# A change to a kernel

A Trainium2 kernel in Tile. Each change is traced through the code before it is run; then its result is given, and at the end why.

## The inputs

From the reference program:

~~~python
D_MODEL = 1024
BATCH = 1
SEQ = 1024
DEPTH = 1
ATTN_WIDTH = D_MODEL // 2
SSM_WIDTH = D_MODEL - ATTN_WIDTH
HEAD_DIM = 64
N_Q_HEADS = ATTN_WIDTH // HEAD_DIM
N_KV_HEADS = 2
Q_PER_KV = N_Q_HEADS // N_KV_HEADS
KV_WIDTH = N_KV_HEADS * HEAD_DIM
WINDOW = 128
BLOCK = 128
SSM_GROUP = 16
N_SSM_GROUPS = SSM_WIDTH // SSM_GROUP
STATE = 64
D_FF = 4 * D_MODEL
IN_WIDTH = ATTN_WIDTH + 2 * KV_WIDTH + SSM_WIDTH
N_MOD = 6
EPS = 1e-6
NEG_INF = -1e30
DT_MIN = 1e-3
DT_MAX = 1e-1
kernel_name = "hymba_swa_s5_sqrelu_adaln"
_drawn_inputs = setup_inputs
def setup_inputs(seed: int = 0) -> dict:
    key = jax.random.key(seed)
    ks = jax.random.split(key, 32)
    f32 = jnp.float32
    def nrm(k, shape, scale):
        return jax.random.normal(k, shape, f32) * scale
    def gain(k, shape):
        return 1.0 + 0.05 * jax.random.normal(k, shape, f32)
    L, G, P, C = DEPTH, N_SSM_GROUPS, STATE, SSM_GROUP
    n_idx = jnp.arange(P, dtype=f32)[None, None, :]
    return {
        "x": nrm(ks[0], (BATCH, SEQ, D_MODEL), 1.0),
        "c": nrm(ks[1], (BATCH, D_MODEL), 1.0),
        "w_ada": nrm(ks[2], (L, D_MODEL, N_MOD * D_MODEL), 0.5 * D_MODEL ** -0.5),
        "b_ada": nrm(ks[3], (L, N_MOD * D_MODEL), 0.02),
        "pre_mix_g": gain(ks[4], (L, D_MODEL)),
        "w_in": nrm(ks[5], (L, D_MODEL, IN_WIDTH), D_MODEL ** -0.5),
        "attn_sinks": nrm(ks[6], (L, N_Q_HEADS), 0.5),
        "lam_re": -0.5 * jnp.exp(0.05 * jax.random.normal(ks[7], (L, G, P), f32)),
        "lam_im": math.pi * n_idx + 0.01 * jax.random.normal(ks[8], (L, G, P), f32),
        "log_dt": jax.random.uniform(ks[9], (L, G), f32, math.log(DT_MIN), math.log(DT_MAX)),
        "b_re": nrm(ks[10], (L, G, P, C), (2.0 * C) ** -0.5),
        "b_im": nrm(ks[11], (L, G, P, C), (2.0 * C) ** -0.5),
        "c_re": nrm(ks[12], (L, G, C, P), (2.0 * P) ** -0.5 * 4.0),
        "c_im": nrm(ks[13], (L, G, C, P), (2.0 * P) ** -0.5 * 4.0),
        "d_skip": nrm(ks[14], (L, SSM_WIDTH), 1.0),
        "w_glu": nrm(ks[15], (L, SSM_WIDTH, SSM_WIDTH), SSM_WIDTH ** -0.5),
        "b_glu": nrm(ks[16], (L, SSM_WIDTH), 0.02),
        "attn_out_g": gain(ks[17], (L, ATTN_WIDTH)),
        "ssm_out_g": gain(ks[18], (L, SSM_WIDTH)),
        "w_out": nrm(ks[19], (L, D_MODEL, D_MODEL), D_MODEL ** -0.5),
        "post_mix_g": gain(ks[20], (L, D_MODEL)),
        "pre_mlp_g": gain(ks[21], (L, D_MODEL)),
        "w_mlp_in": nrm(ks[22], (L, D_MODEL, D_FF), D_MODEL ** -0.5),
        "w_mlp_out": nrm(ks[23], (L, D_FF, D_MODEL), D_FF ** -0.5),
        "post_mlp_g": gain(ks[24], (L, D_MODEL)),
    }
def setup_inputs(seed=0):
    import zlib
    import numpy as np
    out = dict(_drawn_inputs(seed))
    spreads = {}
    factors = {'pre_mix_g': 3.466,
     'attn_sinks': 3.321,
     'lam_re': 8.0,
     'b_glu': 8.0,
     'attn_out_g': 5.806,
     'ssm_out_g': 5.423,
     'post_mix_g': 3.548,
     'pre_mlp_g': 3.499,
     'post_mlp_g': 4.282}
    for name, (base, spread) in spreads.items():
        noise = np.random.default_rng([zlib.crc32(name.encode()), seed]).standard_normal(out[name].shape)
        drawn = base * np.exp(spread * noise) if base else spread * noise
        out[name] = __import__('jax').numpy.asarray(drawn.astype(out[name].dtype))
    for name, factor in factors.items():
        out[name] = (out[name] * factor).astype(out[name].dtype)
    return out
~~~

## The kernel

This version passes the check below. Parts that the changes do not touch are left out, as marked.

~~~python
import math
from contextlib import ExitStack
import concourse.bass as bass
import concourse.tile as tile
from concourse import mybir
from concourse._compat import with_exitstack
from concourse.masks import make_identity
F32 = mybir.dt.float32
F32R = mybir.dt.float32r
BF16 = mybir.dt.bfloat16
AF = mybir.ActivationFunctionType
ALU = mybir.AluOpType
AX = mybir.AxisListType
P = 128
D = 1024
S = 1024
NT = 8
KC = 8
FF = 4096
NF = FF // P
G = 32
CI = 16
NST = 64
W = 512
EPS = 1e-6
BIG = 1e31
SLOPES = [2.0 ** (-(h + 1)) for h in range(8)]
@with_exitstack
def tile_hymba(ctx: ExitStack, tc: tile.TileContext, x, c, w_ada, b_ada, pre_mix_g, w_in,
               attn_sinks, lam_re, lam_im, log_dt, b_re, b_im, c_re, c_im, d_skip, w_glu,
               b_glu, attn_out_g, ssm_out_g, w_out, post_mix_g, pre_mlp_g, w_mlp_in,
               w_mlp_out, post_mlp_g, out):
    nc = tc.nc
    V, A, PL, T, SY = nc.vector, nc.scalar, nc.gpsimd, nc.tensor, nc.sync
    x = x[0].rearrange("(c j) d -> j c d", j=NT)
    out = out[0].rearrange("(c j) d -> j c d", j=NT)
    w_ada, w_in, w_glu, w_out = w_ada[0], w_in[0], w_glu[0], w_out[0]
    w1, w2 = w_mlp_in[0], w_mlp_out[0]
    cp = ctx.enter_context(tc.tile_pool(name="const", bufs=1))
    sp = ctx.enter_context(tc.tile_pool(name="slots", bufs=1))
    pp = ctx.enter_context(tc.tile_pool(name="psum", bufs=1, space=bass.MemoryType.PSUM))
    dp = ctx.enter_context(tc.tile_pool(name="dram", bufs=1, space=bass.MemoryType.DRAM))
    cnt = [0]
    def nm(s):
        cnt[0] += 1
        return f"{s}_{cnt[0]}"
    def ct(shape, dt, name):
        return cp.tile(shape, dt, tag=name, name=nm(name))
    def slot(tag, shape, dt, name):
        return sp.tile(shape, dt, tag=tag, name=nm(name))
    NBANK = {"A": 4, "B": 2, "C": 1, "D": 1}
    def ps(tag, name="ps"):
        return pp.tile([P, 512], F32, tag=tag, name=nm(name), bufs=NBANK[tag])
    rot = [0]
    def psR(tags, name="pr"):
        rot[0] += 1
        return ps(tags[rot[0] % len(tags)], name)
    def bc(ap, axis, n):
        a = ap.unsqueeze(axis)
        sh = list(a.shape)
        sh[axis] = n
        return a.broadcast_to(sh)
    def f32(ap):
        return ap.bitcast(F32)
    def mm3(ps, lh, ll, rh, rl, first, last):
        T.matmul(ps, lh, rh, start=first, stop=False)
        T.matmul(ps, lh, rl, start=False, stop=False)
        T.matmul(ps, ll, rh, start=False, stop=last)
    def tt(e, o, a, b, op):
        e.tensor_tensor(o, a, b, op=op)
    MUL, ADD, SUB = ALU.mult, ALU.add, ALU.subtract
# ... lines 72 to 84 left out
    def small_loads():
        vrow = S5[:, 3840:3968]
        A.dma_start(vrow[0:8], pre_mlp_g.rearrange("o (r f) -> (o r) f", f=P))
        A.dma_start(vrow[8:12], b_glu.rearrange("o (r f) -> (o r) f", f=P))
        for kv in range(2):
            A.dma_start(vrow[12:16, kv * 64:kv * 64 + 64],
                        attn_out_g[0].rearrange("(k i d) -> k i d", k=2, i=4)[kv])
        A.dma_start(vrow[16:20], ssm_out_g.rearrange("o (r f) -> (o r) f", f=P))
        A.dma_start(dsk, d_skip[0].rearrange("(g c) -> g c", c=CI))
        A.dma_start(snk, attn_sinks[0].partition_broadcast(P))
# ... lines 95 to 97 left out
    ad = {}
    def pin(ins):
        tc.keep_in_program_order(ins)
    def load_x(j):
        pin(SY.dma_start(xn[j // 4][:, j % 4, :], x[j]))
    def load_k(k):
        ad[k] = []
        for q in range(2):
            a = slot((("S0", "S1"), ("S2", "S3"), ("S6", "G2S"))[k % 3][q], [P, 4, 2, P], F32, "ad")
            for s in range(2):
                pin(SY.dma_start(a[:, :, s, :], w_ada_k[:, 4 * q:4 * q + 4, s, k, :]))
            ad[k].append(a)
    def load_wu(k):
        pin(SY.dma_start(wur[:, k % 2], w_in[k * P:(k + 1) * P, 768:1280]))
    for j in range(4):
        load_x(j)
    pin(SY.dma_start(vrow[64:112], b_ada.rearrange("o (r f) -> (o r) f", f=P)))
    pin(SY.dma_start(vrow[112:120], pre_mix_g.rearrange("o (r f) -> (o r) f", f=P)))
    load_k(0)
    for k in range(2):
# ... lines 118 to 131 left out
    vps = ps("D")
# ... lines 133 to 146 left out
    def ada_parts(srcs):
        n = 1
        for d in srcs[0].shape[1:]:
            n *= d
        ap_ = ps("D", "ada")
        for q in range(KC):
            c0 = 32 * (q % 4)
            T.matmul(ap_[c0:c0 + 32, 0:n], cact32[:, q], srcs[q], start=q < 4, stop=q >= 4)
        n_ada[0] += 1
        o = parts_ada[:, n_ada[0] % 2, 0:n]
        A.activation(o, ap_[:, 0:n], AF.Copy)
        return o, ap_[:, 2 * P:2 * P + n]
    vps = ps("C", "vps")
# ... lines 160 to 164 left out
    def rsqrt(o, i):
        PL.tensor_scalar(o, i, EPS, None, op0=ADD)
        tt(PL, o, o, nhalf[:, 0:1], ALU.pow)
# ... lines 168 to 170 left out
    def params0():
# ... lines 172 to 179 left out
        MAGIC = 12582912.0
# ... lines 181 to 194 left out
    def params1():
# ... lines 196 to 215 left out
        pps = ps("C", "pps")
# ... lines 217 to 231 left out
        for _ in range(3):
# ... lines 233 to 237 left out
            tt(V, rho, rho, rho, MUL)
    ms = ct([P, NT], F32, "ms")
    rr = ct([P, NT], F32, "rr")
    def norm_x(j):
        t = xn[j // 4][:, j % 4, :]
        A.activation(junk, t, AF.Square, scale=1.0 / 32.0, accum_out=ms[:, j:j + 1])
        rsqrt(rr[:, j:j + 1], ms[:, j:j + 1])
        if j != 2:
            V.tensor_scalar(t, t, rr[:, j:j + 1], None, op0=MUL)
        else:
            A.activation(t, t, AF.Copy, scale=rr[:, j:j + 1])
    def w_split(k):
        wr = wur[:, k % 2]
        A.activation(wuh[:, k, :], wr, AF.Copy)
        tt(PL, wul[:, k, :], wr, f32(wuh[:, k, :]), SUB)
# ... lines 253 to 258 left out
    S5 = slot("B7", [P, 4096], F32, "s5")
    braw = S5[:, 0:1024].rearrange("p (v g c) -> p v g c", v=2, g=G)
    craw = S5[:, 1024:1536].rearrange("p (q n) -> p q n", q=4)
    def c_loads():
        for h in range(2):
            src = (c_re, c_im)[h][0]
            pin(SY.dma_start(craw[:, :, 64 * h:64 * h + 64], src.rearrange("(q g) c n -> (g c) q n", q=4)))
    bb = S5[:, 2048:3072].rearrange("p (v g c) -> p v g c", v=2, g=G)
    pw = slot("PW", [P, 2, 8, G], F32, "pw")
# ... lines 268 to 282 left out
    def b_loads():
        for h in range(2):
            src = (b_re, b_im)[h][0]
            pin(SY.dma_start(braw[64 * h:64 * h + 64, 0], src.rearrange("g p c -> p g c")))
    def params2():
        A.activation(braw[0:64, 1], braw[64:128, 0], AF.Copy, scale=-1.0)
# ... lines 289 to 299 left out
    def vecs2():
        small_loads()
        vps = ps("C", "vps")
        T.transpose(vps[:, 0:20], S5[0:20, 3840:3968], ident[0:20, 0:20])
        V.tensor_copy(vt[:, 64:84], vps[:, 0:20])
# ... lines 305 to 315 left out
        fps = ps("C", "fps")
# ... lines 317 to 325 left out
    def u_step(j, k):
        if k == 0:
            ups[j] = ps("A", "u")
        h, o = j // 4, (j % 4) * P
        mm3(ups[j], hh[h][:, k, o:o + P], hl[h][:, k, o:o + P], wuh[:, k, :], wul[:, k, :],
            k == 0, k == KC - 1)
    def h_step(k, h):
        tp = ps("B", "xt")
        for jj in range(4):
            T.transpose(tp[:, jj * P:(jj + 1) * P], xn[h][:, jj, k * P:(k + 1) * P], ident)
        full = hf[:, k % 2]
        A.activation(full, tp, AF.Identity, scale=G1[:, k:k + 1], bias=sh1[:, k:k + 1])
        A.activation(hh[h][:, k, :], full, AF.Copy)
        tt(V, hl[h][:, k, :], full, f32(hh[h][:, k, :]), SUB)
# ... lines 340 to 378 left out
    def ada_acc(s, acc, raws):
        for q in range(KC):
            ab = slot(raws[q % len(raws)], [P, D], F32, "adm")
            pin(SY.dma_start(ab, w_ada_v[q, :, s * D:(s + 1) * D]))
            if q == 0:
                V.tensor_scalar(acc, ab, cact[:, 0:1], None, op0=MUL)
            else:
                V.scalar_tensor_tensor(acc, ab, cact[:, q:q + 1], acc, op0=MUL, op1=ADD)
            yield
    def mods2():
        for s in (3, 4):
            acc = slot("G1S", [P, D], F32, "macc")
            yield from ada_acc(s, acc, ("S3", "S6", "S7"))
            mp = ps("D", "mp")
            for k in range(KC):
                T.matmul(mp[:, k:k + 1], acc[:, k * P:(k + 1) * P], ones[:, 0:1], start=True, stop=True)
            if s == 3:
                tt(V, sh2, mp[:, 0:KC], bT[:, 24:32], ADD)
            else:
                tt(V, G2, mp[:, 0:KC], bsc[:, 1], ADD)
                tt(V, G2, G2, g_mlp, MUL)
            yield
    gd5 = dp.tile([P, D], F32, name="gate5")
    g1 = {}
    def gate_end(s, acc, gain, tag):
        brow = slot(tag, [1, D], F32, "brow")
        SY.dma_start(brow, b_ada[:, s * D:(s + 1) * D])
        tt(V, acc[0:1], acc[0:1], brow, ADD)
        gb = slot(tag, [P, D], F32, "gb")
        SY.dma_start(gb, gain[0].partition_broadcast(P))
        g = acc if s == 2 else gb
        for h in range(2):
            gp = ps("D", "gp")
            sl = slice(h * 512, h * 512 + 512)
            T.matmul(gp, ones, acc[:, sl], start=True, stop=True)
            tt(V, g[:, sl], gp, gb[:, sl], MUL)
        if s == 5:
            SY.dma_start(gd5, g)
    def gates():
        for s, gain in ((5, post_mlp_g), (2, post_mix_g)):
            acc = slot("G1S", [P, D], F32, "macc")
            yield from ada_acc(s, acc, ("S3", "S7"))
            if s == 5:
                gate_end(s, acc, gain, "S7")
                yield
        g1[0] = acc
    bg = mods2()
    def bg_steps(n):
        for _ in range(n):
            next(bg, None)
    for k in range(KC):
        h_step(k, 1)
        if k % 2 == 0:
            f_group(4 + k // 2)
        bg_steps(2)
    usb = slot("B8", [P, G, 8, CI], F32, "usb")
    for j in range(8):
        if j >= 4:
            for k in range(KC):
                u_step(j, k)
            bg_steps(1)
        A.activation(usb[:, :, 7 - j, :], ups[j].rearrange("p (g c) -> p g c", g=G), AF.Copy)
    U = slot("B9", [P, G, P], F32, "U")
    for qg in range(8):
# ... lines 443 to 445 left out
        A.activation(U[:, 4 * qg:4 * qg + 4].rearrange("p g n -> p (g n)"), tp, AF.Copy)
    cs = slot("G2S", [P, 2, G, 16], F32, "cs")
    R = slot("JK", [P, 512], F32, "R")
    V.tensor_copy(cs[:, 0, :, 0], par[:, 4])
# ... lines 450 to 472 left out
    def cs4(v, gs):
        return cs[:, v, gs].unsqueeze(2).broadcast_to([P, 4, 8, 16])
    def gCd(t):
        return t.rearrange("p (g C d) -> p g C d", g=4, C=8)
    for qg in range(8):
        vp, vs = [psR("AABABAC", "vp") for _ in range(2)]
        for g in range(4):
            gg = 4 * qg + g
            for c0, c1, src in ((0, P, 128 * gg - 1),) if gg else ((0, 1, 0), (1, P, 0)):
                rhs = Uf[:, src:src + c1 - c0]
                cols = slice(g * P + c0, g * P + c1)
# ... lines 484 to 496 left out
    kT = slot("S4", [P, 8, P], F32, "kT")
    vT = slot("S6", [P, 8, P], F32, "vT")
    def scan():
        k1, k2 = m2[:, 0, 0:G], m2[:, 0, G:2 * G]
        for C in range(8):
            if C:
                y, x0 = Vs[:, C - 1, :, 15], Vs[:, C, :, 0]
                tt(V, k1, y, Bt[:, 0], MUL)
                tt(V, k2[0:64], y[64:128], Bt[64:128, 1], MUL)
                tt(V, k2[64:128], y[0:64], Bt[0:64, 1], MUL)
                tt(V, x0, x0, k1, ADD)
                tt(V, x0, x0, k2, ADD)
            blk = Vs[:, C].rearrange("p g d -> p (g d)")
            V.tensor_tensor_scan(blk, R, blk, 0.0, op0=MUL, op1=ADD)
    def tables():
        cst = S5[:, 0:1024].rearrange("p (v g c) -> p v g c", v=2, g=G)
        cps = ps("C", "cps")
        for q in range(4):
            T.transpose(cps[:, q * P:(q + 1) * P], craw[:, q, :], ident)
        V.tensor_scalar(cst[:, 0].rearrange("p g c -> p (g c)"), cps, sgn[:, 0:1], None, op0=MUL)
        A.activation(cst[0:64, 1], cst[64:128, 0], AF.Copy)
        A.activation(cst[64:128, 1], cst[0:64, 0], AF.Copy, scale=-1.0)
        Gs = slot("B6", [P, G, 8, CI], F32, "Gs")
        for qg in range(4):
            tg = S5[:, 3072:3968].rearrange("p (g s c) -> p g s c", g=8, s=7)
            gs = slice(8 * qg, 8 * qg + 8)
            shp = [P, 8, 7, CI]
            pwr = pw[:, 0, 0:7, gs].rearrange("p s g -> p g s").unsqueeze(3).broadcast_to(shp)
            pwi = pw[:, 1, 0:7, gs].rearrange("p s g -> p g s").unsqueeze(3).broadcast_to(shp)
            A.activation(Gs[:, gs, 0], cst[:, 0, gs], AF.Copy)
            tt(V, Gs[:, gs, 1:8], bc(cst[:, 0, gs], 2, 7), pwr, MUL)
            tt(V, tg, bc(cst[:, 1, gs], 2, 7), pwi, MUL)
            tt(V, Gs[:, gs, 1:8], Gs[:, gs, 1:8], tg, ADD)
        Kt = slot("B8", [CI, G, P], F32, "K")
        for b in range(2):
            kp = psR("CB", "kp")
            for r in range(4):
                for q in range(4):
                    gg = 16 * b + 4 * r + q
                    T.matmul(kp[32 * q:32 * q + CI, r * P:(r + 1) * P], bb[:, 0, gg],
                             Gs[:, gg].rearrange("p s c -> p (s c)"), start=True, stop=True)
            for q in range(4):
                A.activation(Kt[:, 16 * b + q:16 * b + 16:4], kp[32 * q:32 * q + CI].rearrange("p (r n) -> p r n", r=4),
                             AF.Copy)
        dps = psR("CB", "dps")
        T.transpose(dps[0:CI, 0:G], dsk, ident[0:G, 0:G])
        dsT = ct([CI, G], F32, "dsT")
        V.tensor_copy(dsT, dps[0:CI, 0:G])
        kd = S5[0:CI, 1536:2048].rearrange("p (g c) -> p g c", g=G)
        tt(V, kd, bc(ident[0:CI, 0:CI], 1, G), bc(dsT, 2, CI), MUL)
        tt(V, Kt[:, :, 0:CI], Kt[:, :, 0:CI], kd, ADD)
        Tt = slot("B7", [P, G, P], F32, "T")
        A.activation(Tt, bc(ident, 1, G), AF.Copy, scale=0.0)
        for s in range(8):
            j = 7 - s
            SY.dma_start(Tt[CI * s:CI * s + CI, :, CI * j:P], Kt[:, :, 0:P - CI * j])
        return Gs, Tt
    bg = gates()
    for m in [4, 5, 0, 1, 2, 3]:
        wr = slot("S0", [P, KC, P], F32, "wr")
        ws = []
        for kh in range(2):
            k4 = slice(4 * kh, 4 * kh + 4)
            if m < 4:
                for kv in range(2):
                    SY.dma_start(wr[:, k4, kv * 64:kv * 64 + 64], w_in_q[:, k4, kv, m, :])
            else:
                SY.dma_start(wr[:, k4, :], w_in_k[:, k4, m - 4, :])
            w_ = slot(("S1", "S2")[kh], [P, 2, 4, P], F32R, "wqk")
            A.activation(w_[:, 0], wr[:, k4], AF.Copy)
            tt(V, w_[:, 1], wr[:, k4], f32(w_[:, 0]), SUB)
            ws.append(w_)
        dst = (qT[:, m] if m < 4 else (kT, vT)[m - 4])
        pq = [ps("A", "pq") for _ in range(2)]
        for k in range(KC):
            w_ = ws[k // 4]
            for h in range(2):
                mm3(pq[h], w_[:, 0, k % 4], w_[:, 1, k % 4], hh[h][:, k, :], hl[h][:, k, :], k == 0, k == KC - 1)
        for h in range(2):
            o = dst.rearrange("p n (j l) -> p j n l", j=8)[:, 4 * h:4 * h + 4]
            A.activation(o, pq[h].rearrange("p (j n l) -> p j n l", j=4, n=8), AF.Copy,
                         scale=0.125 if m < 4 else 1.0)
        if m == 4:
            scan()
        elif m == 5:
            Gs, Tt = tables()
        else:
            bg_steps(6)
    bg_steps(99)
    z = slot("B8", [P, 8, W], F32, "z")
    Gw = slot("S7", [P, 2, 4, P], F32, "Gw")
    m3 = slot("S3", [P, 2, 512], F32, "m3")
    def states_out(qg):
        gs = slice(4 * qg, 4 * qg + 4)
        gw = Gw[:, qg % 2]
        SY.dma_start(gw[0:64], Gs[64:128, gs].rearrange("p g s c -> p g (s c)"))
        SY.dma_start(gw[64:128], Gs[0:64, gs].rearrange("p g s c -> p g (s c)"))
        y = Vs[:, :, gs].rearrange("p C g d -> p g C d")
        t = (m2, m3)[qg % 2]
        for v in range(2):
            tt(V, gCd(t[:, v]), y, cs4(v, gs), MUL)
        yp = psR("CD", "yp")
        for g in range(4):
            gg = 4 * qg + g
            yo = yp[:, g * P:(g + 1) * P]
            T.matmul(yo, U[:, gg, :], Tt[:, gg, :], start=True, stop=False)
            T.matmul(yo, t[:, 0, g * P:(g + 1) * P], Gs[:, gg].rearrange("p s c -> p (s c)"),
                     start=False, stop=False)
            T.matmul(yo, t[:, 1, g * P:(g + 1) * P], gw[:, g], start=False, stop=True)
        A.activation(z[:, :, 64 * qg:64 * qg + 64].rearrange("p i (g o) -> p g i o", g=4),
                     yp.rearrange("p (g i o) -> p g i o", g=4, i=8), AF.Gelu_apprx_tanh)
    zz = {}
    def z_parts(f, h):
        zh, zl = zz["zh"], zz["zl"]
        tp = psR("CD", "zt")
        for i in range(4):
            T.transpose(tp[:, i * P:(i + 1) * P], z[:, 4 * h + i, f * P:(f + 1) * P], ident)
        sl = slice(h * 512, h * 512 + 512)
        A.activation(zh[:, f, sl], tp, AF.Copy)
        tt(V, zl[:, f, sl], tp, f32(zh[:, f, sl]), SUB)
    hd = [[slot((("B2", "B3"), ("B9", "B4"))[v][h], [P, 2, 4, 512], F32R, "hd") for h in range(2)]
          for v in range(2)]
    AB = slot("B0", [P, 4, 1024], F32, "AB")
    ABf = AB.rearrange("p a b -> p (a b)")
    SB = ABf[:, 0:2064].rearrange("p (u i k) -> p u i k", u=4, i=4)
    Vd = ABf[:, 2064:3088].rearrange("p (n d) -> p n d", n=8)
    PB = slot("B1", [P, 4, 1024], F32, "PB")
    rf = ABf[:, 2064:2320].rearrange("p (h q) -> p h q", h=2)
    tmp = ABf[:, 2320:2576].rearrange("p (h q) -> p h q", h=2)
    dtab = ABf[:, 2576:2832].rearrange("p (h q) -> p h q", h=2)
    tb16 = ABf[:, 3088:3728].bitcast(BF16)
    before = ABf[:, 3728:3856]
    slI = tb16[:, 0:1024].rearrange("p (i q) -> p i q", i=8)
    dt16 = tb16[:, 1024:1280]
    sgb = slot("G2S", [P, 2, 512], F32, "sg")
    PL.iota(rf.rearrange("p h (j l) -> p h j l", j=8), [[-128, 2], [-1, 8], [-8, 16]], base=128,
            channel_multiplier=0, allow_small_or_imprecise_dtypes=True)
    for i in range(8):
        V.tensor_scalar(slI[:, i], ident, -SLOPES[i], None, op0=MUL)
    rc = ct([P, 1], F32, "rc")
    tt(V, tmp[:, 1], rf[:, 1], ident, MUL)
    V.tensor_reduce(rc, tmp[:, 1], axis=AX.X, op=ADD, negate=True)
    V.tensor_scalar(before, rf[:, 1], rc, 0.0, op0=ADD, op1=ALU.is_gt)
    V.tensor_scalar(dtab, rf, rc, None, op0=ADD)
    V.tensor_scalar(tmp, dtab, 0.0, None, op0=ALU.is_lt)
    V.scalar_tensor_tensor(tmp, dtab, 128.0, tmp, op0=ALU.is_ge, op1=ADD)
    V.scalar_tensor_tensor(dt16.rearrange("p (h q) -> p h q", h=2), tmp, BIG, dtab, op0=MUL, op1=ADD)
    Vt = PB[:, 3].rearrange("p (n d) -> p n d", n=8)
# ... lines 645 to 653 left out
    def unit_heads(t, u):
        return t.rearrange("p (v t i) -> p t v i", v=2, t=2)[:, u % 2]
    def scores(u):
        n, i2 = u // 2, u % 2
        k0 = 0 if n else 1
        Sb = SB[:, u % 4]
        st_ = ct([P, 2, 4], F32, f"sm{u % 4}")
        nmx, den = st_[:, 0], st_[:, 1]
        sps = [ps("A", "sc") for _ in range(2)]
        sc = [sps[e // 2][:, 256 * (e % 2) + 128 * k0:256 * (e % 2) + 256] for e in range(4)]
        prev = None
        for i in range(2):
            for t in range(2):
                for kv in range(2):
                    if t == 0:
                        ins = T.matmul(sc[2 * kv + i], slI[:, 4 * kv + 2 * i2 + i], dt16[:, 128 * k0:],
                                       start=True, stop=False)
                    else:
                        ins = T.matmul(sc[2 * kv + i], qT[64 * kv:64 * kv + 64, 2 * i2 + i, n, :],
                                       kT[64 * kv:64 * kv + 64, n - 1 + k0:n + 1, :].rearrange("p n k -> p (n k)"),
                                       start=False, stop=True)
                    if prev is not None:
                        tc.add_manual_dep(ins.ins, prev.ins.name,
                                          mybir.DependencyInfo(mybir.DependencyClass.NoSync, mybir.DependencyReason.DATA),
                                          reason="pairs of row groups")
                    prev = ins
        for kv in range(2):
            o = Sb[:, 2 * kv:2 * kv + 2, 0:P]
            if n:
                V.tensor_reduce(o, sps[kv].rearrange("p (i h k) -> p i k h", i=2, h=2), axis=AX.X, op=ALU.max)
            else:
                A.activation(o, sps[kv].rearrange("p (i k) -> p i k", i=2)[:, :, P:], AF.Copy)
        V.tensor_reduce(nmx, Sb, axis=AX.X, op=ALU.max, negate=True)
        for i in range(4):
            A.activation(Sb[:, i], Sb[:, i], AF.Exp, bias=nmx[:, i:i + 1], accum_out=den[:, i:i + 1])
        V.reciprocal(den, den)
        tt(V, Sb[:, :, 0:P], Sb[:, :, 0:P], bc(den, 2, P), MUL)
        if u + 4 < 16:
            sink(u)
    def sink(u):
        A.activation(SB[:, u % 4, :, P].rearrange("p (v i) -> p v i", v=2), unit_heads(snk, u), AF.Copy)
    def probs_t(u):
        Sb = SB[:, u % 4]
        tp = ps("B", "pt")
        for i in range(4):
            T.transpose(tp[:, i * P:(i + 1) * P], Sb[:, i, 0:P], ident)
        A.activation(PB[:, u % 3, 0:512], tp, AF.Copy)
        if u >= 2:
            e_ = u // 2 >= 8
            src = PB[:, u % 3, 0:512] if e_ else tp
            tt(PL if e_ else V, PB[:, u % 3, 512:1024].rearrange("p (i q) -> p i q", i=4),
               src.rearrange("p (i q) -> p i q", i=4), bc(before, 1, 4), MUL)
    def values(n):
        op = ps("A", "pv")
        for u in (2 * n, 2 * n + 1):
            PT = PB[:, u % 3]
            c0 = 256 * (u % 2)
            for e, vs in enumerate((Vt, Vd)[:2 if n else 1]):
                for kv in range(2):
                    T.matmul(op[64 * kv:64 * kv + 64, c0:c0 + 256], vs[:, n, 64 * kv:64 * kv + 64],
                             PT[:, 512 * e + 256 * kv:512 * e + 256 * kv + 256],
                             start=(e == 0), stop=(e == 1 or n == 0))
        ov = op.rearrange("p (i j l) -> p i j l", i=4, j=8)
        for h in range(2):
            js = slice(4 * h, 4 * h + 4)
            oh, ol = [hd[0][h][:, e].rearrange("p k (j n l) -> p k j n l", j=4, n=8)[:, :, :, n, :] for e in range(2)]
            A.activation(oh, ov[:, :, js], AF.Copy)
            tt(V, ol, ov[:, :, js], f32(oh), SUB)
        sq = sqb[:, n % 2].rearrange("p (i q) -> p i q", i=4)
        A.activation(sq.rearrange("p i q -> p (i q)"), op, AF.Square)
        tt(PL, sq[:, 0:2], sq[:, 0:2], sq[:, 2:4], ADD)
        tt(PL, ssav[:, :, n, :], sq[:, 0].rearrange("p (j l) -> p j l", j=8),
           sq[:, 1].rearrange("p (j l) -> p j l", j=8), ADD)
    w_glu_k = w_glu.rearrange("(k p) f -> p k f", p=P)
    th = slot("JK", [P, W], F32, "th")
    ssz = ct([P, NT], F32, "ssz")
    gl = {}
    def glu_w():
        gl["h"] = [slot(("S0", "S1")[i], [P, 2, W], F32R, "wgh") for i in range(2)]
        gl["l"] = [slot(("S2", "S6")[i], [P, 2, W], F32R, "wgl") for i in range(2)]
        gl["b"] = slot("PW", [1, W], F32, "bgr")
        SY.dma_start(gl["b"], b_glu)
        for i, t in enumerate(("G2S", "S3")):
            wr = slot(t, [P, 2, W], F32, "wgr")
            SY.dma_start(wr, w_glu_k[:, 2 * i:2 * i + 2, :])
            A.activation(gl["h"][i], wr, AF.Copy)
            tt(V, gl["l"][i], wr, f32(gl["h"][i]), SUB)
        gl["sg"] = slot("G2S", [P, 2, W], F32, "sg")
    def glu(j):
        gp = ps("D", "gl")
        sl = slice(j * P, j * P + P)
        zh, zl = zz["zh"], zz["zl"]
        for k in range(4):
            mm3(gp, zh[:, k, sl], zl[:, k, sl], gl["h"][k // 2][:, k % 2], gl["l"][k // 2][:, k % 2], k == 0, False)
        T.matmul(gp, ones[0:1], gl["b"], start=False, stop=True)
        A.activation(th, gp, AF.Tanh, scale=0.5)
        sg = gl["sg"][:, j % 2]
        V.scalar_tensor_tensor(sg, th, 1.0, z[:, j], op0=ADD, op1=MUL)
        A.activation(th, sg, AF.Square, scale=0.5 / 32.0, accum_out=ssz[:, j:j + 1])
    def glu_t(j):
        sg = gl["sg"][:, j % 2]
        tp = ps("C", "gt")
        for f in range(4):
            T.transpose(tp[:, f * P:(f + 1) * P], sg[:, f * P:(f + 1) * P], ident)
        o = slice((j % 4) * P, (j % 4) * P + P)
        hi, lo = [hd[1][j // 4][:, e, :, o] for e in range(2)]
        tv = tp.rearrange("p (f t) -> p f t", f=4)
        A.activation(hi, tv, AF.Copy, scale=0.5)
        V.scalar_tensor_tensor(lo, tv, 0.5, f32(hi), op0=MUL, op1=SUB)
    ra = ct([P, 16], F32, "ra")
    def rms_attn(ss):
        rp = ps("D", "rp")
        o = ra[:, 0:8]
        for j in range(NT):
            T.matmul(rp[:, j:j + 1], ss[:, j * P:(j + 1) * P], ones[:, 0:1], start=True, stop=True)
        V.tensor_scalar(o, rp[:, 0:8], 1.0 / W, EPS, op0=MUL, op1=ADD)
        tt(PL, o, o, nhalf[:, 0:8], ALU.pow)
    def rms_ssm():
        o = ra[:, 8:16]
        V.tensor_scalar(o, ssz, 1024.0 / W, EPS, op0=MUL, op1=ADD)
        tt(PL, o, o, nhalf[:, 0:8], ALU.pow)
    woh, wol, wor = {}, {}, {}
    def wout_load(v, i):
        wr = wor[v, i] = slot(("S3", "S0", "S1", "S2")[i], [P, D], F32, "wor")
        if v == 0:
            for kv in range(2):
                r0 = (kv * 4 + i) * 64
                SY.dma_start(wr[64 * kv:64 * kv + 64, :], w_out[r0:r0 + 64, :])
        else:
            SY.dma_start(wr, w_out[W + i * P:W + (i + 1) * P, :])
    def wout_hi(v, i):
        A.activation(woh[v][:, i, :], wor[v, i], AF.Copy, scale=(g_att, g_ssm)[v][:, i:i + 1])
    def wout_lo(v, i):
        return V.scalar_tensor_tensor(wol[v][:, i, :], wor[v, i], (g_att, g_ssm)[v][:, i:i + 1],
                                      f32(woh[v][:, i, :]), op0=MUL, op1=SUB)
    def wol0():
        wol[0] = slot("B5", [P, 4, D], F32R, "wol")
        for i in range(4):
            pin(wout_lo(0, i))
    def po(j, v, banks, evict):
        h, o = j // 4, (j % 4) * P
        for nh in range(2):
            sl = slice(nh * 512, nh * 512 + 512)
            p_ = psR(banks, "po")
            for i in range(4):
                T.matmul(p_, hd[v][h][:, 0, i, o:o + P], woh[v][:, i, sl], start=i == 0, stop=False)
                T.matmul(p_, hd[v][h][:, 1, i, o:o + P], woh[v][:, i, sl], start=False, stop=False)
            for i in range(4):
                T.matmul(p_, hd[v][h][:, 0, i, o:o + P], wol[v][:, i, sl], start=False, stop=i == 3)
            evict(sl, p_)
    mixd = dp.tile([NT, P, D], F32, name="mixd")
    def po_ssm(j):
        mt = slot(("S6", "G2S")[j % 2], [P, D], F32, "mixs")
        po(j, 1, "CD", lambda sl, p_: A.activation(mt[:, sl], p_, AF.Copy, scale=ra[:, 8 + j:9 + j]))
        SY.dma_start(mixd[j], mt)
    for u in range(4):
        sink(u)
    class Ordered:
        matmul = staticmethod(lambda *a, **k: pin(nc.tensor.matmul(*a, **k)))
        transpose = staticmethod(lambda *a, **k: pin(nc.tensor.transpose(*a, **k)))
    def glu_w_gate():
        glu_w()
        gate_end(2, g1[0], post_mix_g, "S3")
        wout_load(1, 0)
        zz["zh"] = slot("B6", [P, 4, S], F32R, "zh")
        zz["zl"] = slot("B7", [P, 4, S], F32R, "zl")
        for i in range(4):
            z_parts(i // 2, i % 2)
    def heads_w():
        rms_ssm()
        woh[1] = slot("B8", [P, 4, D], F32R, "woh")
        wol[1] = slot("B7", [P, 4, D], F32R, "wol")
        woh[0] = slot("B6", [P, 4, D], F32R, "woh")
        for i in range(4):
            if i:
                wout_load(1, i)
            wout_hi(1, i)
            wout_lo(1, i)
        for i in range(4):
            wout_load(0, i)
    def glus(*js):
        for j in js:
            glu(j)
            if j:
                glu_t(j - 1)
    T = Ordered
    beside = {
        6: glu_w_gate,
        7: lambda: [z_parts(i // 2, i % 2) for i in range(4, 8)],
        8: lambda: glus(0, 1),
        9: lambda: glus(2, 3),
        10: lambda: glus(4, 5),
        11: lambda: [glus(6, 7), glu_t(7), heads_w()],
        13: lambda: po_ssm(0),
        14: lambda: [[wout_hi(0, i) for i in range(4)], wol0(), po_ssm(1)],
        15: lambda: po_ssm(2),
    }
    for u in range(3):
        scores(u)
        if u < 2:
            states_out(u)
    for u in range(16):
        if u + 3 < 16:
            scores(u + 3)
        probs_t(u)
        if u < 6:
            states_out(u + 2)
        elif u in beside:
            beside[u]()
        if u % 2:
            values(u // 2)
    for j in range(3, 8):
        po_ssm(j)
    T = nc.tensor
    hp = [slot(("B0", "B2")[h], [P, 2, 4, 512], F32R, "h2") for h in range(2)]
    hs = [slot(("B1", "B9")[h], [P, 2, 2, 2, 512], F32R, "h2s") for h in range(2)]
    xs = dp.tile([NT, P, D], F32, name="xs")
    m1s = ct([P, 4, NT], F32, "m1s")
    def h2_part(j, mx_):
        h, o = j // 4, (j % 4) * P
        full = slot("S3", [P, KC, P], F32, "h2f")
        for q in range(2):
            tp = psR("BC", "x2t")
            ks = slice(4 * q, 4 * q + 4)
            for i in range(4):
                k = 4 * q + i
                T.transpose(tp[:, i * P:(i + 1) * P], mx_[:, k * P:(k + 1) * P], ident)
            for i in range(4):
                k = 4 * q + i
                if j == NT - 1 and q == 1:
                    V.tensor_scalar(full[:, k], tp[:, i * P:(i + 1) * P], G2[:, k:k + 1], sh2[:, k:k + 1],
                                    op0=MUL, op1=ADD)
                else:
                    A.activation(full[:, k], tp[:, i * P:(i + 1) * P], AF.Identity, scale=G2[:, k:k + 1],
                                 bias=sh2[:, k:k + 1])
            if q == 0:
                src = full[:, ks].rearrange("p (a b) t -> p a b t", a=2)
                hi, lo = [hs[h][:, :, e, :, o:o + P] for e in range(2)]
            else:
                src = full[:, ks]
                hi, lo = [hp[h][:, e, :, o:o + P] for e in range(2)]
            V.tensor_copy(hi, src)
            tt(V, lo, src, f32(hi), SUB)
    junk = slot("JK", [P, D], BF16, "junk")
    g1p = g1[0]
    mx = {}
    def po_attn(j):
        mx[j] = slot(("S6", "S7", "S1")[j % 3], [P, D], F32, "mix")
        SY.dma_start(mx[j], mixd[j])
        po(j, 0, "A", lambda sl, p_: V.scalar_tensor_tensor(mx[j][:, sl], p_, ra[:, j:j + 1], mx[j][:, sl],
                                                            op0=MUL, op1=ADD))
    rms_attn(ssa)
    def rsqrt2(o, i0, i1):
        PL.tensor_scalar(o, i0, i1, EPS, op0=ADD, op1=ADD)
        tt(PL, o, o, nhalf[:, 0:1], ALU.pow)
    def residual(j):
        jc = slice(j, j + 1)
        xin = slot("S4", [P, D], F32, "xin")
        SY.dma_start(xin, x[j])
        mx_ = mx[j]
        if j < NT - 1:
            A.activation(junk, mx_, AF.Square, scale=1.0 / 32.0, accum_out=m1s[:, 0, jc])
            tt(PL, mx_, mx_, g1p, MUL)
            rsqrt(m1s[:, 1, jc], m1s[:, 0, jc])
            V.scalar_tensor_tensor(xin, mx_, m1s[:, 1, jc], xin, op0=MUL, op1=ADD)
            SY.dma_start(xs[j], xin)
            A.activation(junk, xin, AF.Square, scale=1.0 / 32.0, accum_out=m1s[:, 2, jc])
            rsqrt(m1s[:, 3, jc], m1s[:, 2, jc])
            V.tensor_scalar(mx_, xin, m1s[:, 3, jc], None, op0=MUL)
            return
        hv = [slice(0, 512), slice(512, 1024)]
        mg = slot("B8", [P, 4, D], F32, "mg")[:, 0]
        for e, sl in enumerate(hv):
            A.activation(junk[:, sl], mx_[:, sl], AF.Square, scale=1.0 / 32.0, accum_out=mls[:, e:e + 1])
            tt(V, mg[:, sl], mx_[:, sl], g1p[:, sl], MUL)
        rsqrt2(m1s[:, 1, jc], mls[:, 0:1], mls[:, 1:2])
        for e, sl in enumerate(hv):
            V.scalar_tensor_tensor(xin[:, sl], mg[:, sl], m1s[:, 1, jc], xin[:, sl], op0=MUL, op1=ADD)
            A.activation(junk[:, sl], xin[:, sl], AF.Square, scale=1.0 / 32.0, accum_out=mls[:, 2 + e:3 + e])
        SY.dma_start(xs[j], xin)
        rsqrt2(m1s[:, 3, jc], mls[:, 2:3], mls[:, 3:4])
        for sl in hv:
            V.tensor_scalar(mx_[:, sl], xin[:, sl], m1s[:, 3, jc], None, op0=MUL)
    mls = ct([P, 4], F32, "mls")
    for j in range(NT):
        po_attn(j)
        if j:
            h2_part(j - 1, mx[j - 1])
        residual(j)
    NP_ = NF // 2 - 2
    NPA = NF // 2
    acct = [slot(("B3", "B4", "B5")[h], [P, 2, 4, 512], F32, "facc") for h in range(3)]
    acc = [acct[k // 2][:, k % 2] for k in range(6)]
    w1p = w1.rearrange("(k p) (c f) -> c p k f", p=P, f=2 * P)
    w1c = w1.rearrange("(k p) (c f) -> c p k f", p=P, f=P)
    w2c = w2.rearrange("(c p) (l d) -> c p l d", p=P, l=2)
    def parts(hi, lo, src):
        A.activation(hi, src, AF.Copy)
        tt(V, lo, src, f32(hi), SUB)
    ht = [slot(("B8", "B7")[i], [P, 2, 2, 2, 512], F32R, "h2t") for i in range(2)]
    hb = [hs[0][:, 0], hs[0][:, 1], hs[1][:, 1], ht[0][:, 0], ht[0][:, 1], ht[1][:, 0], ht[1][:, 1]]
    def h_operands():
        tm = [acct[i // 4][:, (i % 4) // 2, 2 * (i % 2):2 * (i % 2) + 2] for i in range(8)]
        b11, b12, b21, b22, t3, t2, t1, t4 = tm
        for i, (o, x_) in enumerate(((b11, hb[0]), (b21, hb[1]), (b22, hb[2]), (b12, hs[1][:, 0]))):
            tt((PL, PL, V, V)[i], o, f32(x_[:, 0]), f32(x_[:, 1]), ADD)
        tt(V, t3, b22, b12, SUB)
        tt(V, t2, t3, b11, ADD)
        parts(hb[5][:, 0], hb[5][:, 1], t2)
        parts(hb[6][:, 0], hb[6][:, 1], t3)
        tt(PL, t1, b22, t2, SUB)
        parts(hb[4][:, 0], hb[4][:, 1], t1)
        tt(PL, t4, b21, t2, SUB)
        parts(hb[3][:, 0], hb[3][:, 1], t4)
    RB = 6
    w1t = [slot(t, [P, 2, 2, 2, P], F32R, "w1") for t in ("S2", "S5", "S1")]
    s0 = slot("S0", [P, 4, 2 * P], F32, "w1r")
    w1r = slot("PW", [P, 4, P], F32, "w1r")
    KIND = ("A11", "Qa", "Qa'", "A12", "S3", "S2", "S1", "S4", "Qb", "Qb'", "A22")
    NB = len(KIND)
    ring = dict(made=0, free=-4, done=set())
    def block(m):
        return w1t[(m % RB) // 2][:, m % 2]
    def where(p, kind):
        return NB * (p - 1) + KIND.index(kind)
    def make(m):
        p = m // NB + 1
        kind = KIND[m % NB]
        a11, a12 = s0[:, 0:2, 0:P], s0[:, 2:4, 0:P]
        a21, a22 = s0[:, 0:2, P:2 * P], s0[:, 2:4, P:2 * P]
        if kind == "A11":
            SY.dma_start(s0, w1p[p][:, 0:4])
        if kind in ("Qa", "Qb"):
            SY.dma_start(w1r, w1c[2 * p + (kind == "Qb")][:, 4:8])
        if kind == "S3":
            tt(PL, a21, a11, a21, SUB)
        if kind == "S2":
            tt(PL, a21, a22, a21, SUB)
        if kind == "S1":
            tt(PL, a11, a21, a11, ADD)
        if kind == "S4":
            tt(PL, a12, a12, a21, SUB)
        src = {"A11": a11, "A12": a12, "S3": a21, "S2": a21, "S1": a11, "S4": a12, "A22": a22,
               "Qa": w1r[:, 0:2], "Qa'": w1r[:, 2:4], "Qb": w1r[:, 0:2], "Qb'": w1r[:, 2:4]}[kind]
        b = block(m)
        parts(b[:, 0], b[:, 1], src)
    def make_ahead():
        while ring["made"] < min(ring["free"] + RB, NB * (NPA - 1)):
            make(ring["made"])
            ring["made"] += 1
    def used(*ms):
        ring["done"].update(ms)
        while ring["free"] in ring["done"]:
            ring["free"] += 1
        make_ahead()
    ft = [slot(t, [P, 2, 512], F32, "f") for t in ("G2S", "S4", "S6", "S7")]
    tmpc = slot("JK", [P, 512], F32, "tmpc")
    def f_blocks(p):
        u_, v_ = ft[2 * (p % 2)], ft[2 * (p % 2) + 1]
        return u_[:, 0], u_[:, 1], v_[:, 0], v_[:, 1]
    def relu2(o):
        A.activation(o, o, AF.Relu)
        A.activation(o, o, AF.Square)
    PROD = {"P1": (0, "A11"), "P2": (1, "A12"), "P3": (2, "S4"), "P4": (3, "A22"), "P5": (4, "S1"),
            "P6": (5, "S2"), "P7": (6, "S3")}
    def pair_in(p):
        f11, f12, f21, f22 = f_blocks(p)
        q = {}
        tags = {"Qa1": "C"}
        for st in ("P1", "Qa0", "P2", "Qa1", "P6", "P7", "P5", "P3", "Qb0", "P4", "Qb1"):
# ... lines 1024 to 1027 left out
            if st[0] == "P":
# ... lines 1029 to 1035 left out
                ms = (m,)
            else:
                m, h = where(p, st[0:2]), int(st[2])
                for i in range(4):
# ... lines 1040 to 1042 left out
                    if i < 3:
                        yield
                ms = (m, m + 1) if h else ()
            if st == "P1":
                A.activation(f12, q[st], AF.Copy)
            elif st == "P2":
                tt(V, f11, q[into], f12, ADD)
                relu2(f11)
            elif st == "P6":
                tt(V, f21, q[st], f12, ADD)
            elif st == "P7":
                tt(V, f12, q[st], f21, ADD)
            elif st == "P5":
                tt(V, f21, q[st], f21, ADD)
                tt(V, f22, q[st], f12, ADD)
            elif st == "P3":
                tt(V, f21, q[into], f21, ADD)
                relu2(f21)
            elif st == "P4":
                tt(V, f12, q[into], f12, ADD)
                relu2(f12)
            elif st == "Qb1":
                tt(V, f22, q[st], f22, ADD)
                relu2(f22)
# ... lines 1067 to 1069 left out
    def pair_first():
# ... lines 1071 to 1073 left out
        for c_ in range(2):
            SY.dma_start(w1r, w1c[c_][:, 4:8])
            for i in range(4):
                src = s0[:, 2 * i:2 * i + 2, c_ * P:(c_ + 1) * P] if i < 2 else w1r[:, 2 * i - 4:2 * i - 2]
                parts(bl[c_][i][:, 0], bl[c_][i][:, 1], src)
        make_ahead()
        f_ = f_blocks(0)
        for h in range(2):
            for c_ in range(2):
                q = ps("A", "fi")
                for k in range(8):
                    b = bl[c_][k // 2]
                    r = [hp[h][:, e, k - 4] if k > 3 else hs[h][:, k // 2, e, k % 2] for e in range(2)]
                    mm3(q, b[:, 0, k % 2], b[:, 1, k % 2], r[0], r[1], k == 0, k == 7)
                    if k == 7:
# ... lines 1089 to 1096 left out
    def w2_load(p, name, to):
        j, l = int(name[1]) - 1, int(name[2]) - 1
        SY.dma_start(to, w2c[2 * p + j, :, l, :])
    SEQ = ((0, (0, 1)), (6, (5,)), (1, (0,)), (3, (3,)), (4, (4,)), (5, (1,)), (2, (2,)))
    NS = len(SEQ)
    def convert(n):
# ... lines 1103 to 1108 left out
        def pt(e, src):
            parts(o[:, e, 0], o[:, e, 1], src)
        if i == 0:
            pt(1, B11)
            pt(0, F11)
        elif i == 1:
            tt(PL, B12, B22, B12, SUB)
            pt(1, B12)
            tt(V, F21, F11, F21, SUB)
            pt(0, F21)
            tt(PL, B11, B12, B11, ADD)
        elif i == 2:
            pt(1, B21)
            pt(0, F12)
            tt(PL, B21, B21, B11, SUB)
            tt(PL, B12, B22, B11, SUB)
        elif i == 3:
            pt(1, B21)
            pt(0, F22)
# ... lines 1128 to 1130 left out
            w2_load(p + 1, "B11", B21)
        elif i == 4:
            pt(1, B12)
            pt(0, F11)
            w2_load(p + 1, "B22", B12)
        elif i == 5:
            pt(1, B11)
            pt(0, F21)
            w2_load(p + 1, "B12", B11)
        else:
            pt(1, B22)
            pt(0, F12)
            w2_load(p + 1, "B21", B22)
            w2b.update(B11=B21, B22=B12, B12=B11, B21=B22)
    VIA = ((0, 3), (1, 3), (5, 3), (4, 3), (6, 3), (2, 3), (3, 3))
    seen = set()
    def collect(p_, k, t, n):
        a = acc[n][:, t]
        if (n, t) not in seen:
            seen.add((n, t))
            A.activation(a, p_, AF.Copy)
        elif (k, t) in VIA:
            A.activation(tmpc, p_, AF.Copy)
            tt(PL, a, a, tmpc, ADD)
        else:
            tt(V, a, a, p_, ADD)
    def pair_out(p):
        for i, (k, into) in enumerate(SEQ):
            n = NS * p + i
            convert(n + 2)
            o = ops[n % 3]
            for t in range(4):
                q = psR("BBD", "fo")
                sl = slice(t * P, (t + 1) * P)
                mm3(q, o[:, 0, 0, sl], o[:, 0, 1, sl], o[:, 1, 0], o[:, 1, 1], True, True)
                for n_ in into:
                    collect(q, k, t, n_)
                yield
    def join(t):
        a11, u2, a12, a21, p5, u3 = [acc[n][:, t] for n in range(6)]
        tt(PL, u3, u3, u2, ADD)
        tt(V, a12, a12, u2, ADD)
        tt(V, a12, a12, p5, ADD)
        tt(PL, a21, a21, u3, ADD)
        tt(PL, u3, u3, p5, ADD)
        for j, l, o in ((t, 0, a11), (t, 1, a12), (t + 4, 0, a21), (t + 4, 1, u3)):
            res[j, l] = o
    res = {}
    m2s = ct([P, 4, NT], F32, "m2s")
    def plain(ci, fo, wo):
        p, j = ci // 2, ci % 2
        f_ = f_blocks(p)
        for h in range(2):
            sl = slice(512 * h, 512 * h + 512)
            parts(fo[0][:, sl], fo[1][:, sl], f_[2 * h + j])
            b = ("B11", "B12", "B21", "B22")[2 * j + h]
            parts(wo[0][:, sl], wo[1][:, sl], w2b[b])
            if p + 1 < NPA:
                w2_load(p + 1, b, w2b[b])
        f2s[ci] = (*fo, *wo)
    f2s = {}
    def mlp_last(cs):
# ... lines 1193 to 1195 left out
        SY.dma_start(g2p, gd5)
        for j in range(NT):
            o = j * P
            cols = [slice(0, 512), slice(512, 1024)]
            xin = slot(("S0", "S3", "S2", "S1")[j % 4], [P, D], F32, "xo")
            SY.dma_start(xin, xs[j])
            if j == NT - 1:
                cols = [slice(0, 512), slice(512, 768), slice(768, 1024)]
            for e_, sl in enumerate(cols):
# ... lines 1205 to 1212 left out
                ag = ag_[:, j % 4, sl]
                tt(V if j == NT - 1 and e_ else PL, ag, a, g2p[:, sl], MUL)
            r_ = m2s[:, 3, j:j + 1]
            if j == NT - 1:
                tt(PL, m2s[:, 0, j:j + 1], m2s[:, 0, j:j + 1], m2s[:, 1, j:j + 1], ADD)
            rsqrt2(r_, m2s[:, 0, j:j + 1], m2s[:, len(cols) - 1, j:j + 1])
# ... lines 1219 to 1221 left out
    def run(g):
        for _ in g:
            pass
# ... lines 1225 to 1227 left out
    for _ in range(16):
        next(g)
    h2_part(NT - 1, mx[NT - 1])
    w2t = [slot(t, [P, 2, 512], F32, "w2r") for t in ("S3", "G1S")]
    w2b.update(B11=w2t[0][:, 0], B12=w2t[0][:, 1], B21=w2t[1][:, 0], B22=w2t[1][:, 1])
    for b in ("B11", "B22", "B12", "B21"):
        w2_load(0, b, w2b[b])
    g1 = pair_in(1)
    for _ in range(4):
        next(g1)
    run(g)
    h_operands()
    convert(0)
    convert(1)
    for p in range(NP_):
        g = pair_in(p + 1) if p else g1
        for _ in range(4 if p else 0):
            next(g)
        for _ in pair_out(p):
# ... lines 1247 to 1250 left out
    t = hs[1][:, 0].rearrange("p a b t -> p a (b t)")
    t2_ = [slot(("S4", "G2S")[e], [P, D], F32R, "w2s") for e in range(2)]
    plain(NF - 3, (t[:, 0], t[:, 1]), t2_)
    run(pair_in(NP_ + 1))
# ... lines 1255 to 1261 left out
_INS = ['x', 'c', 'w_ada', 'b_ada', 'pre_mix_g', 'w_in', 'attn_sinks', 'lam_re', 'lam_im', 'log_dt',
        'b_re', 'b_im', 'c_re', 'c_im', 'd_skip', 'w_glu', 'b_glu', 'attn_out_g', 'ssm_out_g', 'w_out',
        'post_mix_g', 'pre_mlp_g', 'w_mlp_in', 'w_mlp_out', 'post_mlp_g']
_OUTS = [((1, 1024, 1024), 'float32')]
def kernel(**inputs):
# ... lines 1267 to 1273 left out
    for name in _INS:
        a = _np.ascontiguousarray(inputs[name])
        arrays[f"in_{name}_dram"] = a
        args.append(nc.dram_tensor(f"in_{name}_dram", a.shape, _mybir.dt.from_np(a.dtype), kind="ExternalInput").ap())
    for i, (shape, dtype) in enumerate(_OUTS):
        dt = _mybir.dt.from_np(_np.dtype(dtype))
        args.append(nc.dram_tensor(f"out_{i}_dram", shape, dt, kind="ExternalOutput").ap())
# ... lines 1281 to 1286 left out
~~~

## The check

Each version is built for the chip and then run in the instruction-level simulator with its race detector on. The run must end, and the outputs must be finite and agree with the reference within bounds. A version can fail by a data race, a semaphore race, a deadlock, NaN or inf, wrong values, a read of memory that it has not written, or a refusal by the build. The simulator fills memory that was never written with NaN and refuses most reads of bytes that still belong to an earlier tile. Tile gives a tile its slot at its first write; tiles of one tag take their slots in the order in which the code first writes them, while other ready work may be reordered; a deadlock over slots is found when the kernel is built.

## Change 1, to the kernel above

~~~diff
--- before.py
+++ after.py
@@ -576,12 +576,11 @@
             o = dst.rearrange("p n (j l) -> p j n l", j=8)[:, 4 * h:4 * h + 4]
             A.activation(o, pq[h].rearrange("p (j n l) -> p j n l", j=4, n=8), AF.Copy,
                          scale=0.125 if m < 4 else 1.0)
+        bg_steps(5)
         if m == 4:
+            Gs, Tt = tables()
+        elif m == 5:
             scan()
-        elif m == 5:
-            Gs, Tt = tables()
-        else:
-            bg_steps(6)
     bg_steps(99)
     z = slot("B8", [P, 8, W], F32, "z")
     Gw = slot("S7", [P, 2, 4, P], F32, "Gw")
@@ -786,10 +785,12 @@
     def wout_lo(v, i):
         return V.scalar_tensor_tensor(wol[v][:, i, :], wor[v, i], (g_att, g_ssm)[v][:, i:i + 1],
                                       f32(woh[v][:, i, :]), op0=MUL, op1=SUB)
-    def wol0():
+    def heads_w0():
         wol[0] = slot("B5", [P, 4, D], F32R, "wol")
         for i in range(4):
-            pin(wout_lo(0, i))
+            wout_load(0, i)
+            wout_hi(0, i)
+            wout_lo(0, i)
     def po(j, v, banks, evict):
         h, o = j // 4, (j % 4) * P
         for nh in range(2):
@@ -813,14 +814,13 @@
         transpose = staticmethod(lambda *a, **k: pin(nc.tensor.transpose(*a, **k)))
     def glu_w_gate():
         glu_w()
-        gate_end(2, g1[0], post_mix_g, "S3")
-        wout_load(1, 0)
         zz["zh"] = slot("B6", [P, 4, S], F32R, "zh")
         zz["zl"] = slot("B7", [P, 4, S], F32R, "zl")
         for i in range(4):
             z_parts(i // 2, i % 2)
     def heads_w():
         rms_ssm()
+        wout_load(1, 0)
         woh[1] = slot("B8", [P, 4, D], F32R, "woh")
         wol[1] = slot("B7", [P, 4, D], F32R, "wol")
         woh[0] = slot("B6", [P, 4, D], F32R, "woh")
@@ -829,8 +829,6 @@
                 wout_load(1, i)
             wout_hi(1, i)
             wout_lo(1, i)
-        for i in range(4):
-            wout_load(0, i)
     def glus(*js):
         for j in js:
             glu(j)
@@ -844,27 +842,25 @@
         9: lambda: glus(2, 3),
         10: lambda: glus(4, 5),
         11: lambda: [glus(6, 7), glu_t(7), heads_w()],
+        12: lambda: gate_end(2, g1[0], post_mix_g, "S0"),
         13: lambda: po_ssm(0),
-        14: lambda: [[wout_hi(0, i) for i in range(4)], wol0(), po_ssm(1)],
+        14: lambda: [heads_w0(), po_ssm(1)],
         15: lambda: po_ssm(2),
     }
     for u in range(3):
+        states_out(u)
+    for u in range(3):
         scores(u)
-        if u < 2:
-            states_out(u)
     for u in range(16):
         if u + 3 < 16:
             scores(u + 3)
         probs_t(u)
-        if u < 6:
-            states_out(u + 2)
+        if u < 5:
+            states_out(u + 3)
         elif u in beside:
             beside[u]()
         if u % 2:
             values(u // 2)
-    for j in range(3, 8):
-        po_ssm(j)
-    T = nc.tensor
     hp = [slot(("B0", "B2")[h], [P, 2, 4, 512], F32R, "h2") for h in range(2)]
     hs = [slot(("B1", "B9")[h], [P, 2, 2, 2, 512], F32R, "h2s") for h in range(2)]
     xs = dp.tile([NT, P, D], F32, name="xs")
@@ -937,9 +933,12 @@
     mls = ct([P, 4], F32, "mls")
     for j in range(NT):
         po_attn(j)
+        if j + 3 < NT:
+            po_ssm(j + 3)
         if j:
             h2_part(j - 1, mx[j - 1])
         residual(j)
+    T = nc.tensor
     NP_ = NF // 2 - 2
     NPA = NF // 2
     acct = [slot(("B3", "B4", "B5")[h], [P, 2, 4, 512], F32, "facc") for h in range(3)]
~~~

### Trace

1. The hunks in order.
 - (a) Projection loop: `bg_steps(5)` runs on every m; `tables()` moves to m == 4 and `scan()` to m == 5. Tags G1S, S3, S7 (gates), B6, B7, B8 (tables); banks C, B, D.
 - (b) `wol0` becomes `heads_w0`, which loads and splits `wor[0,i]` in turn; the vector pin goes. Tags B5, S3, S0, S1, S2.
 - (c) `glu_w_gate` loses `gate_end(2, ...)` and `wout_load(1, 0)`.
 - (d) `heads_w` gains `wout_load(1, 0)` and loses the four `wout_load(0, i)`.
 - (e) `beside[12]` runs `gate_end` on tag S0; `beside[14]` calls `heads_w0`.
 - (f) `states_out(0..2)` run before `scores(0..2)`; the loop then issues 3..7.
 - (g) `po_ssm(3..7)` move into the `po_attn` loop, and `T = nc.tensor` moves below that loop. Tags S6, G2S, S7, S1; banks A, B, C, D.

2. Hunk (a), generator counts. Does the gate work still finish? The earlier `bg = mods2()` yields 9 times for each of two s, 18 in all, and receives 16 + 4 steps, so it is exhausted. `gates()` yields 8 + 1 + 8 = 17 times; six trips of 5 give 30 steps. `g1[0] = acc` is therefore set before `bg_steps(99)`. Closed.

3. Hunk (a), tables before scan. `tables` allocates Gs in B6, Kt in B8 (after `usb`) and Tt in B7 (after `S5`). `scan` reads `R` (JK), `Vs`, `m2` and `Bt`; the definitions of `Bt`, `m2` and `Vs` are left out. If one of them were a view of `S5`, Tt would have to wait for scan's reads. Nothing printed shows that, so no finding rests here. The printed body of `tables` reads `craw`, `bb`, `pw`, `dsk` and nothing that `scan` writes.

4. Hunk (a), gate 5. `gate_end(5, ...)` is reached on the ninth `next`, in the m = 5 trip. It takes S7 for `brow` and then `gb`; `brow` is read by the add into `acc[0:1]` before `gb` needs the slot. Two `gp` tiles take D in turn, each freed by its multiply. No cycle.

5. Hunks (b), (c), (d), the S tags. S3 sequence: m3, wgr, wor[1,0], wor[0,0]. S0: wgh, wor[1,1], brow, gb, wor[0,1]. Each holder's last reader is traced before the next holder's first write: wgh ends with `glu(7)`, wor[1,1] with `wout_lo(1,1)`, and gb with the second multiply of `gate_end`. At u = 14, `wor[0,i]` is loaded before `wout_hi(0,i)` and `wout_lo(0,i)` read it. `wout_lo` reads `woh[0]`, written by `wout_hi` just before. Every wor tile is [P, 1024] fp32, 4096 bytes, the same as `wr` in S0, so no slot grows. Closed.

6. Hunk (e). Does the gate reach its reader in time? `g1p = g1[0]` is read in `residual`, traced after u = 12, and it names the same `acc` tile in G1S, next reused by `w2t`. `gp` tiles take D after glu(7) and ahead of `po_ssm(0)`. Vector multiplies read one PSUM input and one SBUF input. Closed.

7. Hunk (f). states_out covers 0, 1, 2, then u + 3 = 3..7 for u = 0..4. z_parts first runs at u = 6, after 7. Index 5 is absent from `beside`, so that trip does nothing extra. All z columns are written. Closed.

8. Hunk (g), `T`. While `Ordered` remains bound, the loop uses only `T.matmul` and `T.transpose`, and no return value of theirs is used there. `h2_part(NT - 1, ...)` later runs with `nc.tensor`. Closed as to names.

9. Hunk (g), slots. The mover writes `mt = slot(("S6", "G2S")[j % 2], ...)`, while `mx[j] = slot(("S6", "S7", "S1")[j % 3], ...)`. Both use S6, with one buffer. By hand:
 - j = 0: `mx[0]` takes S6 after mixs(2). `po_ssm(3)` takes G2S. `residual(0)` rewrites `mx[0]`.
 - j = 1: `mx[1]` takes S7. `po_ssm(4)` takes S6, since 4 % 2 = 0. Only afterwards comes `h2_part(0, mx[0])`, which reads all of `mx[0]`.
 So mixs(4) cannot get S6 until the eight transposes of `h2_part(0)` have read `mx[0]`. Can those transposes still run first?

10. The PSUM side. In `po_ssm(4)`, `po(j, 1, "CD", ...)` calls `psR` once per `nh`, on consecutive values of `rot`; with two tags, one tile falls on C and one on D. Each has one bank (`"C": 1, "D": 1`). The matmuls can fill both, because po_ssm(3) evicts to G2S. Their release needs `A.activation(mt[:, sl], p_, ...)`, the first write of mt, which waits for S6.
 `h2_part(0)` calls `psR("BC", "x2t")` twice consecutively, with no other `psR` between, so one tile falls on B and one on C, whatever the parity. Tiles of tag C are first written in code order: po's C tile, then x2t's. The x2t C tile needs the single C bank that po_ssm(4) holds.

11. The cycle: eviction of po_ssm(4)'s C tile waits for S6; S6 waits for the last transpose of `mx[0]`; four of those transposes wait for bank C; bank C waits for that eviction. Reordering among ready work cannot break it, as tag order fixes C and the release of `mx[0]` requires all its readers. The pins only tighten the order further. In the former code all `po_ssm` stores to S6 preceded `mx[0]`, so no such loop existed.

12. Remaining trips. po_ssm(5) uses G2S; po_ssm(6) at j = 3 wants S6 while `mx[3]` was just allocated there, and `mx[3]` is read by `h2_part(3)` at j = 4, so mixs(6) has its eviction behind `h2_part(2)`, which also needs C. The same trap recurs: C is held until `mx[3]` is freed, while an earlier x2t tile needs C. DRAM order for `mixd[j]` is sound in the text, the store being traced before the load.

13. Weighing: the loop of step 11 is certain on every schedule and rests on printed lines alone. It is a slot cycle, found when the kernel is built, ahead of any numeric or race check. The unseen home of `Bt` is only a possibility. The forecast is a deadlock over S6 and PSUM tag C at `po_ssm(4)` and `h2_part(0)`.

Verdict before the run: it deadlocks (chance of passing: 3 in 100).

### Result

The version deadlocked.

~~~text
DeadlockException: Deadlock detected!
Tile w2r_466_3700 (needed by I-3702, InstDMACopy from kernel.py::1098) is waiting for a slot of tag 'G1S' of pool 'slots' (bufs=1); all of that tag's slots are held by macc_180_1418.
Tile ops_458_3593 (needed by I-3603, InstActivation from kernel.py::950) is waiting for a slot of tag 'B6' of pool 'slots' (bufs=1); all of that tag's slots are held by woh_334_2673.
Tile g2p_988_8675 (needed by I-8676, InstDMACopy from kernel.py::1195) is waiting for a slot of tag 'S5' of pool 'slots' (bufs=1); all of that tag's slots are held by w1_449_3584.
Tile xo_989_8677 (needed by I-8678, InstDMACopy from kernel.py::1200) is waiting for a slot of tag 'S0' of pool 'slots' (bufs=1); all of that tag's slots are held by w1r_451_3586.
Tile mixs_384_3027 (needed by I-3041, InstActivation from kernel.py::808) is waiting for a slot of tag 'S6' of pool 'slots' (bufs=1); all of that tag's slots are held by mix_374_2925.
Tile x2t_389_3069 (needed by I-3070, InstMatmult from kernel.py::814) is waiting for a slot of tag 'C' of pool 'psum' (bufs=1); all of that tag's slots are held by po_385_3028.
Tile xin_410_3270 (needed by I-3271, InstDMACopy from kernel.py::908) is waiting for a slot of tag 'S4' of pool 'slots' (bufs=1); all of that tag's slots are held by xin_400_3175.
If the tiles on a line above must be live at the same time, raise bufs= for their tag or give some of them another tag.
  line 1280, in kernel: with _tile.TileContext(nc, schedule_with_timeline_sim=True) as tc:
~~~

## Trying a fix

Step 11 found this cycle: mixs_384 of po_ssm(4) waits for S6, held by mix_374, which is mx[0], while x2t_389 of h2_part(0) waits for bank C, held by po_385. Moving the even mixs tiles to S0 removes the S6 edge, including po_ssm(6)'s.

~~~diff
--- before.py
+++ after.py
@@ -805,5 +805,5 @@
     mixd = dp.tile([NT, P, D], F32, name="mixd")
     def po_ssm(j):
-        mt = slot(("S6", "G2S")[j % 2], [P, D], F32, "mixs")
+        mt = slot(("S0", "G2S")[j % 2], [P, D], F32, "mixs")
         po(j, 1, "CD", lambda sl, p_: A.activation(mt[:, sl], p_, AF.Copy, scale=ra[:, 8 + j:9 + j]))
         SY.dma_start(mixd[j], mt)
~~~

On S0 the order becomes gb, mixs(0), wor[0,1], mixs(2), mixs(4), mixs(6), then w1r; each holder's last reader is traced before the next first write. Bank C can then be evicted without mx[0]. The tile is 4096 bytes, as S0 already holds. The main risk is a fault hidden behind the deadlock, such as the moved scan and tables over left-out views, but no B7 wait was reported. Chance of passing: 88 in 100.

The patched version passed the check.

The run confirms that, with the even `mixs` tiles out of S6, this check meets no other fault; the patched version was not run on a chip. The patch cures the fault and keeps the whole change. It gives up some freedom in S0: the load of `wor[0,1]` now waits for the store of `mixs(0)`, `mixs(2)` waits for `wout_lo(0, 1)`, and `s0` waits for the store of `mixs(6)`. S2, also free between these uses, was another choice.

## Why change 1 failed

Two rules decide the case: a tag's slots are held by a live tile, which the message states, and tiles of one tag are first written in code order, which the check's text states. In the passing kernel, `for j in range(3, 8): po_ssm(j)` was traced before `po_attn(0)`, so every `mixs` tile in S6 came ahead of `mx[0]`, and no eviction of `po_ssm` waited for a reader in `h2_part`.

On a chip. The build stops while the instructions are being ordered, so no program exists and nothing reaches a chip.

The trace in hindsight. Steps 9 to 11 decided it, and they hold: the S6 clash, the single C bank and the closed loop, at the first trip the trace named.

Step 3 left open whether the unprinted homes of `Bt`, `m2` and `Vs` let `tables()` run before `scan()`. The patched version keeps that order and passed, so the doubt is settled for this check. The same pass supports the closures of steps 5 to 8. Step 12's second trap, at `po_ssm(6)`, was not run on its own; the repair takes that store out of S6 as well.

To carry over. When a producer is moved into a loop beside a consumer, list the tags both use, in SBUF and PSUM together. If an eviction needs a slot held by a tile whose remaining readers need the bank being evicted, with one buffer each, the order of first writes closes a cycle.
